# A change to a kernel

A Trainium2 kernel in raw Bass. Each change is traced through the code before it is run; then its result is given, and at the end why.

## The inputs

From the reference program:

~~~python
D_MODEL = 1024
BATCH = 1
SEQ = 128
DEPTH = 1
DEC_BATCH = 1
DEC_SEQ = 512
PAST_LEN = 128
GRID_W = 64
Q_BLOCK = 128
ROPE_THETA = 10000.0
LN_EPS = 1e-5
A_HEADS = 8
A_HEAD_DIM = 64
A_V_DIM = 2 * A_HEAD_DIM
B_HEADS = 16
B_KV_HEADS = 4
B_HEAD_DIM = 64
A_QK_W = A_HEADS * 2 * A_HEAD_DIM
A_V_W = A_HEADS * A_V_DIM
B_Q_W = B_HEADS * B_HEAD_DIM
B_KV_W = B_KV_HEADS * B_HEAD_DIM
IN_SPLITS = (A_QK_W, A_QK_W, A_V_W, B_Q_W, B_KV_W, B_KV_W, D_MODEL, D_MODEL)
IN_W = sum(IN_SPLITS)
IN_OFFSETS = [sum(IN_SPLITS[:i + 1]) for i in range(len(IN_SPLITS) - 1)]
N_GROUPS = 4
EXPERTS_PER_GROUP = 4
N_EXPERTS = N_GROUPS * EXPERTS_PER_GROUP
TOP_K_FINE = 2
EXPERT_FF = 512
DEEPNORM_ALPHA = (2 * DEPTH) ** 0.25
DEEPNORM_BETA = (8 * DEPTH) ** -0.25
kernel_name = "hybrid_diffattn_gqa_hiermoe_prefix_ctx_step"
~~~

The reference program's inputs, by name, type and shape:

~~~text
x_prompt: float32 [1, 128, 1024]
x_sample: float32 [1, 512, 1024]
cache_a_k: float32 [1, 1, 128, 8, 2, 64]
cache_a_v: float32 [1, 1, 128, 8, 128]
cache_b_k: float32 [1, 1, 128, 4, 64]
cache_b_v: float32 [1, 1, 128, 4, 64]
c: float32 [1, 1024]
c_ctx: float32 [1024]
w_ada: float32 [1, 1024, 6144]
b_ada: float32 [1, 6144]
w_in: float32 [1, 1024, 6656]
lambda_q1: float32 [1, 64]
lambda_k1: float32 [1, 64]
lambda_q2: float32 [1, 64]
lambda_k2: float32 [1, 64]
a_subln_g: float32 [1, 128]
b_q_g: float32 [1, 64]
b_k_g: float32 [1, 64]
w_br_a: float32 [1, 1024, 1024]
w_br_b: float32 [1, 1024, 1024]
w_o: float32 [1, 1024, 1024]
ln1_g: float32 [1, 1024]
ln1_b: float32 [1, 1024]
w_coarse: float32 [1, 1024, 4]
b_coarse: float32 [1, 4]
w_fine: float32 [1, 1024, 16]
b_fine: float32 [1, 16]
w_gate_up: float32 [1, 16, 1024, 1024]
w_down: float32 [1, 16, 512, 1024]
ln2_g: float32 [1, 1024]
ln2_b: float32 [1, 1024]
~~~

## The kernel

This version passes the check below. Parts that the changes do not touch are left out, as marked.

~~~python
import math
from contextlib import ExitStack
import numpy as np
import concourse.bass as bass
from concourse import mybir
F32 = mybir.dt.float32
F32R = mybir.dt.float32r
I32 = mybir.dt.int32
U32 = mybir.dt.uint32
ACT = mybir.ActivationFunctionType
ALU = mybir.AluOpType
AX = mybir.AxisListType
P = 128
D = 1024
KD = D // P
N_LAT = 512
N_CTX = 128
TL = N_LAT // P
NT = TL + 1
PROMPT = TL
GRID_W = 64
HD = 64
# ... lines 23 to 26 left out
NE = 16
# ... lines 28 to 32 left out
ALPHA = 2 ** 0.25
SCALE = HD ** -0.5
LAMBDA_INIT = 0.8 - 0.6 * math.exp(0.0)
CW = 512
# ... lines 37 to 45 left out
OVER = (PAIRS - NE) // P
TILES = NE + OVER
MORE = TILES - NE
# ... lines 49 to 54 stand in the diff
    for _ in range(3):
        link(dve.tensor_tensor(half, y, y, ALU.mult))
        link(dve.scalar_tensor_tensor(half, half, -0.5, v, ALU.mult, ALU.mult))
        link(dve.scalar_tensor_tensor(y, half, 1.5, y, ALU.add, ALU.mult))
def rsqrt_column(dve, link, y, v, t, shifted):
    link(dve.tensor_scalar(shifted, v.bitcast(I32), 1, None, ALU.logical_shift_right))
# ... lines 61 to 66 left out
    def link(ins):
        count[0] += 1
        ins.then_inc(sem, 1)
        eng.wait_ge(sem, count[0])
    return link
def over(ap, n, shape):
    return ap.unsqueeze(n).to_broadcast(shape)
def hybrid_step(nc, t):
    with ExitStack() as ctx:
        def sb(name, shape, dt=F32, stack=ctx):
            return stack.enter_context(nc.sbuf_tensor(name, shape, dt))
        def sem(name):
            return ctx.enter_context(nc.semaphore(name))
        def dram(name, shape, dt=F32):
            return nc.dram_tensor(name, shape, dt, kind="Internal").ap()
        pair = [ctx.enter_context(nc.psum_tensor(f"psum_pair{i}", [P, 2 * CW], F32)) for i in range(4)]
        q_scr = dram("q_transposed", (MAPS_A + B_HEADS, P, NT * P))
        k_scr = dram("k_transposed", (MAPS_A + B_KV, P, KCOL))
        va_scr = dram("values_a", (P, NT, D))
        vb_scr = dram("values_b", (P, NT, B_KV * HD))
        gate_scr = dram("gate_tanh", (NT, P, 2 * D))
# ... lines 88 to 101 stand in the diff
        w_raw = sb("w_raw", [P, NC_CH, 2, CW])
        w_parts = [sb("w_parts0", [P, 2, NC_CH, 2, CW], F32R)]
        sx = ExitStack()
# ... lines 105 to 117 left out
        tr_ready = sem("turned_ready")
# ... lines 119 to 164 left out
        N_TR = n
# ... lines 166 to 177 left out
        for i, (kind, b, ci, tt) in enumerate(units):
# ... lines 179 to 224 left out
        s3a = ExitStack()
        bundles = [(0, h) for h in range(A_HEADS)] + [(1, g) for g in range(B_KV)]
        sr = ExitStack()
        ada_ring = sb("ada_raw", [P, NC_CH, 2, CW], F32, sr)
        sr.close()
# ... lines 230 to 235 stand in the diff
        mod_parts = sb("mod_parts", [P, 2, CW], F32, s12)
        cond_cols = sb("cond_columns", [P, KD, 32], F32, s12)
        bias12 = sb("ada_bias", [N_ADA, CW], F32, s12)
        cache = sb("cache_k", [P, D + B_KV * HD], F32, s12)
        cosd = sb("rope_cos", [P, TL, HD], F32, s12)
        sind = sb("rope_sin", [P, TL, HD // 2], F32, s12)
        nsin = sb("rope_minus_sin", [P, TL, HD // 2], F32, s12)
        g_q = sb("b_q_gain", [P, HD], F32, s12)
        g_k = sb("b_k_gain", [P, HD], F32, s12)
# ... lines 245 to 275 left out
        PR, RR = 4, 16
# ... lines 277 to 317 left out
        def copy_turned(eng, copy, j):
# ... lines 319 to 322 left out
            dst = ptb[:, j % 2].rearrange("p k q -> p (k q)")[:, 0:w]
            copy(dst, pair[2][:, 0:w]).then_inc(pt_full[j % 2], 1)
        def load_qk(eng, bi, done):
# ... lines 326 to 330 left out
            for g in range(2):
                for part in range(2):
                    eng.dma_start(ktb[s][HD * part:HD * part + HD, 0:nk, g].bitcast(F32),
                                  k_scr[mk:mk + nk, HD * g:HD * g + HD].rearrange("m p q -> p m q")).then_inc(done, 16)
        def load_v(eng, bi, done):
            kind, h = bundles[bi]
            s, w = bi % 2, HD if kind else P
            eng.dma_start(vb[s][:, 0:NT, 0:w], (vb_scr if kind else va_scr)[:, :, w * h:w * h + w]).then_inc(done, 16)
            eng.dma_start(vb[s][:, NT, 0:w], t["cache_b_v"][0, 0, :, h] if kind else t["cache_a_v"][0, 0, :, h]).then_inc(done, 16)
        s4 = ExitStack()
# ... lines 341 to 355 stand in the diff
        rs4 = sb("row_rstd", [P, 1], F32, s4)
        hf4 = sb("row_root_step", [P, 1], F32, s4)
        sh4 = sb("row_shift", [P, 1], I32, s4)
        before = sb("earlier_tokens", [P, P], F32, s4)
        ones = sb("ones", [P, P], F32, s4)
        tab = sb("tables", [P, TAB_W], F32, s4)
        s4a = ExitStack()
        ot_hi.append(sb("oB_turned_hi", [P, KD, NT * P], F32R, s4a))
        ot_lo.append(sb("oB_turned_lo", [P, KD, NT * P], F32R, s4a))
# ... lines 365 to 376 left out
        yb = sb("y_rows", [P, 2, D], F32, s4b)
        xr = sb("x_rows", [P, 2, D], F32, s4b)
        ln1 = sb("ln1_gain_bias", [P, 2, D], F32, s4b)
        bc = sb("mod_rows", [P, 2, 3, D], F32, s4b)
        h2t = sb("h2_turned", [P, KD, P], F32, s4b)
        w_rt = sb("router_weights", [P, KD, NG + NE], F32, s4b)
        b_rt = sb("router_bias", [P, NG + NE], F32, s4b)
        s4b.close()
# ... lines 385 to 391 stand in the diff
        zv = sb("z_var", [P, NT], F32, s7)
        zr = sb("z_rstd", [P, NT], F32, s7)
        zn = sb("z_shift", [P, NT], F32, s7)
        zt = sb("z_root_step", [P, 1], F32, s7)
        zi = sb("z_root_bits", [P, 1], I32, s7)
        s7.close()
# ... lines 398 to 421 left out
        s6 = ExitStack()
        hi_c = sb("w_hi_c", [P, NC_CH, 2, CW], F32R, s6)
        lo_c = sb("w_lo_c", [P, NC_CH, 2, CW], F32R, s6)
        xs = sb("expert_in", [P, D], F32, s6)
        xt_hi = sb("expert_in_hi", [P, KD, P], F32R, s6)
        xt_lo = sb("expert_in_lo", [P, KD, P], F32R, s6)
        th = sb("gate_tanh_rows", [P, FF], F32, s6)
        ac = sb("expert_hidden", [P, FF], F32, s6)
# ... lines 430 to 435 stand in the diff
        ones_done = sem("ones_done")
# ... lines 437 to 443 stand in the diff
        xl_done = sem("expert_in_split")
        moe_used = sem("moe_chunks_used")
# ... lines 446 to 453 left out
        y_copied = sem("expert_out_copied")
        y_st = sem("expert_out_stored")
        y_free = sem("expert_out_free")
# ... lines 457 to 463 stand in the diff
        zn_done = sem("z_normed")
        zg_done = sem("z_scaled")
# ... lines 466 to 472 stand in the diff
            return ((w_raw, raw_in, NB), (raw_b, raw_b_in, 0), (raw_c, raw_c_in, 0))[place][0][:, c]
        def landed(place, turn, c):
# ... lines 475 to 513 left out
        x4_in = [sem(f"x_rows_in{i}") for i in range(2)]
        ya_done = sem("y_normed")
        x1_done = sem("x1_done")
# ... lines 517 to 524 stand in the diff
                tail_no["wo", tt, 0], tail_no["wo", tt, 1] = n, n + 1
                n += 2
            if tt >= 2:
# ... lines 528 to 533 left out
        N_PJ2, N_TR2 = n, N_TR + 4 * NT
# ... lines 535 to 538 left out
        def _(sp):
# ... lines 540 to 546 left out
            def ada_weights(ci):
                if ci >= 2 and ci != 4:
                    sp.wait_ge(pj_ready, pj_no[ada_unit[ci - 2 if ci < 4 else ci - 1]] + 1)
                for c in range(NC_CH):
                    dst, done, _ = ada_place(ci, c)
                    sp.dma_start(dst, ada_chunk(ci, c)).then_inc(done, 16)
# ... lines 553 to 558 left out
            for i, name in enumerate(("lambda_q1", "lambda_k1", "lambda_q2", "lambda_k2")):
                sp.dma_start(lam_in[:, i], t[name][0:1, :].to_broadcast([P, HD])).then_inc(lam_in_s, 16)
# ... lines 561 to 563 left out
            sp.dma_start(g_q[:], t["b_q_g"][0:1, :].to_broadcast([P, HD])).then_inc(cache_in, 16)
            sp.dma_start(g_k[:], t["b_k_g"][0:1, :].to_broadcast([P, HD])).then_inc(cache_in, 16)
            sp.dma_start(cache[:, 0:D], t["cache_a_k"][0, 0].rearrange("s h n d -> s (h n d)")).then_inc(cache_in, 16)
            sp.dma_start(cache[:, D:], t["cache_b_k"][0, 0].rearrange("s h d -> s (h d)")).then_inc(cache_in, 16)
            for tt in range(NT):
                dst = t["y_prompt"][0] if tt == PROMPT else t["y_sample"][0, tt * P:(tt + 1) * P]
                sp.dma_start(dst, t["ln2_b"][0:1, :].to_broadcast([P, D])).then_inc(out_cleared, 16)
# ... lines 571 to 596 left out
            for i, m in enumerate((2, 3, 4)):
                for cnd in range(2):
                    sp.dma_start(bc[:, cnd, i], mod_scr[cnd:cnd + 1, m * D:(m + 1) * D].to_broadcast([P, D])).then_inc(
# ... lines 600 to 606 left out
                sp.dma_start(w_raw[:, c], expert_chunk(0, 0, c)).then_inc(raw_in[c], 16)
            sp.wait_ge(pj_ready, last_no[NB - 1] + 1)
            for c in range(NC_CH):
# ... lines 610 to 615 stand in the diff
                for c in range(NC_CH):
                    sp.wait_ge(lo_done, NC_CH * (NB + q - 3) + c + 1)
                    sp.dma_start(landing(place, c), expert_chunk(bass.ds(e, 1), r, c).rearrange("p o k n -> p (o k) n")).then_inc(
                        landed(place, 0, c)[0], 16)
            sp.wait_ge(route_done, 1)
            middle = middle_tiles(sp)
            with sp.Fori(0, middle) as i:
# ... lines 623 to 625 left out
            expert_in(up_block(middle + 1), middle + 1, 1)
            expert_in(down_block(middle), middle, 2)
# ... lines 628 to 634 stand in the diff
            def split_hi(b):
                for c in range(NC_CH):
# ... lines 637 to 641 left out
                    act.copy(w_parts[b % 2][:, 0, c], w_raw[:, c]).then_inc(hi_done, 1)
            def after(i):
                kind = units[i][0]
                for j, n in zip(tst_no.get(i, []), tr_no[i]):
                    act.wait_ge(tr_ready, n + 1)
# ... lines 647 to 649 left out
                    act.activation(tst[:, j % TST, 0:nm].rearrange("p m q -> p (m q)"), turned(n)[:, 0:nm * P],
                                   ACT.Copy, scale=SCALE if kind in ("q", "bq") else 1.0).then_inc(tr_free[n % 2], 1)
            def post(i):
                kind, b, ci, tt = units[i]
                if kind == "ada":
                    act.wait_ge(pj_ready, pj_no[i] + 1)
                    if ci >= 2:
                        prev = [q for q, u in enumerate(units) if u[0] == "ada" and u[2] == ci - 2][0]
                        act.wait_ge(tr_ready, tr_no[prev][0] + 1)
                    act.copy(mod_parts[:, ci % 2], bank(pj_no[i])).then_inc(pj_free[pj_no[i] % 4], 1)
                elif kind in ("v", "g", "bkv"):
# ... lines 661 to 664 left out
                    if kind == "g":
                        act.activation(vst[:, j % 2], bank(n), ACT.Tanh, scale=0.5).then_inc(pj_free[n % 4], 1)
                    elif kind == "v":
                        act.copy(vst[:, j % 2], bank(n)).then_inc(pj_free[n % 4], 1)
                    else:
                        act.copy(vst[:, j % 2, 0:256], bank(n)[:, 256:512]).then_inc(v_out, 1)
# ... lines 671 to 679 left out
            act.activation(cond_t[:], cond[:], ACT.Tanh, scale=0.5).then_inc(cond_silu, 1)
            post(0)
            post(1)
            for k in range(KD):
                n = H_GROUP0 + k
                act.wait_ge(tr_ready, n + 1)
                act.copy(h_mod[:, k], turned(n)[:, 0:NT * P]).then_inc(tr_free[n % 2], 1)
# ... lines 687 to 689 left out
            for c in range(NC_CH):
                act.wait_ge(raw_in[c], 16)
                act.copy(w_parts[0][:, 0, c], w_raw[:, c]).then_inc(hi_done, 1)
                for k in (2 * c, 2 * c + 1):
                    act.wait_ge(tr_free[k % 2], (H_GROUP0 + k) // 2 + 1)
                    act.activation(h_mod[:, k, 0:N_LAT], h_mod[:, k, 0:N_LAT], ACT.Identity,
                                   bias=mod_t[:, k, 1:2], scale=mod_t[:, KD + k, 1:2])
                    act.activation(h_mod[:, k, N_LAT:], h_mod[:, k, N_LAT:], ACT.Identity,
                                   bias=mod_t[:, k, 0:1], scale=mod_t[:, KD + k, 0:1]).then_inc(hm_done, 1)
# ... lines 699 to 708 left out
            for j in range(NJ + 2):
                if j < NJ:
                    for m in [m for m in range(jobs[j][4], NM) if maps[m][0] == j]:
# ... lines 712 to 718 left out
                        act.activation(pbuf[:, m % PR, 0:w], spair(m)[:, 0:w], ACT.Exp, bias=nmax[:, m % RR:m % RR + 1],
                                       accum_out=rsum[:, m % RR:m % RR + 1]).then_inc(e_done, 1)
                if 2 <= j and not copied_by_dve(j - 2):
                    copy_turned(act, act.copy, j - 2)
            def load_o(z):
                if z < 2 * NT:
                    if z >= OS:
                        act.wait_ge(tr_ready, TR_O + z - OS + 1)
# ... lines 727 to 730 left out
                    act.dma_start(oin[:, z % OS], o_scr[tt, :, c0:c0 + D]).then_inc(o_in[z % OS], 16)
# ... lines 732 to 737 left out
            def round_o(z):
                n = TR_O + z
                cols = slice((z % NT) * P, (z % NT + 1) * P)
                act.wait_ge(tr_ready, n + 1)
# ... lines 742 to 744 left out
                act.activation(ot_hi[z // NT][:, :, cols], src, ACT.Copy,
                               scale=gcol[:] if z < NT else 1.0).then_inc(oh_done, 1)
            def round_merged(tt):
                n = TR_M + tt
                act.wait_ge(tr_ready, n + 1)
                act.activation(ot_hi[0][:, :, tt * P:(tt + 1) * P], turned(n)[:].rearrange("p (k q) -> p k q", q=P),
                               ACT.Copy, scale=0.5).then_inc(mh_done, 1)
# ... lines 752 to 770 left out
            for tt in range(NT):
                n = TR_H + tt
                act.wait_ge(tr_ready, n + 1)
                if tt:
                    act.wait_ge(pj_ready, tail_no["L", tt - 1] + 1)
                act.copy(h2t[:].rearrange("p k q -> p (k q)"), turned(n)[:]).then_inc(tr_free[n % 2], 1)
            act.wait_ge(exp_in, 1)
            act.activation(ee[:], ex[:], ACT.Exp).then_inc(exp_out, 1)
            for sm in (xh_done, th_done, ah_done, y_copied):
                act.nop().then_inc(sm, OFF)
            def split_hi_moe(block):
                q, place, turn = block
                for c in range(NC_CH):
# ... lines 784 to 786 left out
                    act.copy(expert_hi(place, c), landing(place, c)).then_inc(hi_done, 1)
            def round_x(tile):
                act.wait_ge(x_turned, tile + 1 + OFF)
                act.copy(xt_hi[:].rearrange("p k q -> p (k q)"), pair[1][:]).then_inc(xh_done, 1)
            def gate_tanh(tile, q):
                act.wait_ge(moe_used, used(q + 1))
                act.wait_ge(hid_done, tile + OFF)
                act.activation(th[:], pair[0][:, 0:FF], ACT.Tanh, scale=0.5).then_inc(th_done, 1)
# ... lines 795 to 801 stand in the diff
                               scale=0.5).then_inc(ah_done, 1)
            act.wait_ge(pj_ready, last_no[NB - 1] + 1)
            split_hi_moe((0, 0, 0))
            split_hi_moe((1, 1, 0))
            act.wait_ge(route_done, 1)
            middle = middle_tiles(act)
# ... lines 808 to 822 left out
            split_hi_moe(down_block(middle))
            gate_tanh(middle + 1, gate_block(middle + 1)[0])
            split_hi_moe(last_block(middle + 1))
# ... lines 826 to 849 stand in the diff
            def split_lo(b):
                for c in range(NC_CH):
# ... lines 852 to 854 left out
            def split_heads(i, src, nh):
                j = hl_no[i]
                if j >= 2:
                    dve.wait_ge(tr_ready, tr_no[hl_users[j - 2]][-1] + 1)
# ... lines 859 to 863 left out
            def rope(x, nh, tt, free):
# ... lines 865 to 867 left out
                xs = x.rearrange("p (m d) -> p m d", m=nh)
# ... lines 869 to 880 left out
            def post(i):
# ... lines 882 to 908 left out
                elif kind in ("bq", "bkv"):
# ... lines 910 to 920 left out
                    dve.tensor_tensor(qn[:, 0:w].rearrange(s3, d=HD), bank(n)[:, 0:w].rearrange(s3, d=HD),
                                      over(rs8[:, 0:nh], 2, [P, nh, HD]), ALU.mult).then_inc(pj_free[n % 4], 1)
                    dve.wait_ge(pj_free[n % 4], n // 4 + 1)
                    if kind == "bkv" and tt == PROMPT:
                        s = pst_no[i]
                        dve.wait_ge(pst_st[s % 2], 16 * (s // 2))
                        dst = pst[:, s % 2, 0:w]
                    else:
                        dst = qn[:, 0:w]
# ... lines 930 to 936 left out
            def after(i):
# ... lines 938 to 941 left out
                dve.wait_ge(tr_ready, n + 1)
                if ci < 4:
                    dst = mod_t[:, 4 * ci:4 * ci + 4].rearrange("p k c -> p (k c)")
                    if ci < 2:
                        dve.tensor_copy(dst, turned(n)[:, 0:8]).then_inc(tr_free[n % 2], 1)
                    else:
                        dve.tensor_scalar(dst, turned(n)[:, 0:8], 1.0, None, ALU.add).then_inc(tr_free[n % 2], 1)
                    dve.wait_ge(tr_free[n % 2], n // 2 + 1)
                    dve.nop().then_inc(mod_done, 1)
# ... lines 951 to 961 left out
            dve.tensor_copy(pick_rows[:], over(ident[0:N_ADA, 0:N_ADA], 2, [N_ADA, N_ADA, 2])).then_inc(pick_done, 1)
# ... lines 963 to 995 left out
            dve.tensor_reduce(lam_s[:], lam_in[:, 0:4:2], AX.X, ALU.add).then_inc(lam_sem, 1)
# ... lines 997 to 1033 left out
            def norm_o(z):
# ... lines 1035 to 1041 left out
                dve.tensor_tensor(o, o, over(ors[:], 2, [P, A_HEADS, P]), ALU.mult).then_inc(on_done, 1)
# ... lines 1043 to 1057 left out
            def merge(v):
# ... lines 1059 to 1067 left out
                    dve.tensor_tensor(part, part, gated[:], ALU.add).then_inc(mg_done, 1)
                else:
                    dve.nop().then_inc(mg_done, 1)
# ... lines 1071 to 1077 stand in the diff
            for v in range(4 * NT):
                if v < 2 * NT:
                    rest_o(v)
# ... lines 1081 to 1096 left out
            def row_norm(src, dst, factor, shift, done):
# ... lines 1098 to 1102 left out
                dve.scalar_tensor_tensor(dst, dst, rs4[:], shift, ALU.mult, ALU.add).then_inc(sm, 1)
                dve.wait_ge(sm, val)
            def first_norm(tt):
                cnd = 0 if tt == PROMPT else 1
                y = yb[:, tt % 2]
                if tt >= 2:
                    dve.wait_ge(x1_st[tt % 2], 16 * (tt // 2))
# ... lines 1110 to 1145 left out
            dve.wait_ge(h2_done, NT)
            dve.wait_ge(x1_st[0], 16 * 3)
            dve.wait_ge(x1_st[1], 16 * 2)
# ... lines 1149 to 1166 left out
            for i in range(2):
                link(dve.tensor_tensor(choice[i][:], over(oh_g[:], 3, [P, NT, NG, EPG]),
                                       over(pk[i][:], 2, [P, NT, NG, EPG]), ALU.mult))
            pick = [x[:].rearrange("p t g e -> p t (g e)") for x in choice]
            dve.tensor_tensor(mask[:], pick[0], pick[1], ALU.add).then_inc(mask_done, 1)
# ... lines 1172 to 1177 stand in the diff
            tile_sum = pair[0][:, NT * NE:2 * NT * NE].rearrange("p (t e) -> p t e", e=NE)
            link(dve.tensor_copy(posn[:, 0:NT].rearrange("p t e -> p (t e)"), pair[0][:, 0:NT * NE]))
# ... lines 1180 to 1196 left out
            link(dve.scalar_tensor_tensor(p16, pos, float(P), over(v2[:], 1, [P, NT, NE]), ALU.is_ge, ALU.mult))
            link(dve.tensor_tensor(pos, pos, p16, ALU.add))
            link(dve.tensor_tensor(pos, pos, over(v1, 1, [P, NT, NE]), ALU.add))
            for i in range(2):
# ... lines 1201 to 1206 stand in the diff
                                   over(tab[:, T_MORE:T_MORE + MORE], 2, [P, MORE, NE]), ALU.is_le))
            link(dve.tensor_reduce(cf[:, 1 + NE:], cle[:], AX.X, ALU.add))
            link(dve.tensor_scalar(cf[:, 1 + NE:], cf[:, 1 + NE:], float(NE - 1), None, ALU.min))
            dve.tensor_copy(ctl[:], cf[:]).then_inc(route_done, 1)
            for sm in (xl_done, silu_done, hid_done, al_done):
                dve.nop().then_inc(sm, OFF)
# ... lines 1213 to 1218 left out
            def rest_x(tile):
                dve.wait_ge(xh_done, tile + 1 + OFF)
                dve.tensor_tensor(xt_lo[:].rearrange("p k q -> p (k q)"), pair[1][:],
                                  xt_hi[:].rearrange("p k q -> p (k q)").bitcast(F32), ALU.subtract).then_inc(xl_done, 1)
            def silu(tile):
                dve.wait_ge(th_done, tile + 1 + OFF)
                dve.wait_ge(aturned, tile + OFF)
                dve.scalar_tensor_tensor(ac[:], th[:], 1.0, pair[0][:, 0:FF], ALU.add, ALU.mult).then_inc(silu_done, 1)
            def times_up(tile, q):
                dve.wait_ge(moe_used, used(q + 1))
                dve.wait_ge(silu_done, tile + 1 + OFF)
                dve.tensor_tensor(ac[:], ac[:], pair[0][:, FF:], ALU.mult).then_inc(hid_done, 1)
            def rest_hidden(tile):
                dve.wait_ge(ah_done, tile + 1 + OFF)
# ... lines 1233 to 1238 stand in the diff
            split_lo_moe((1, 1, 0))
            split_lo_moe(gate_block(1))
# ... lines 1241 to 1254 left out
            split_lo_moe(down_block(middle))
            silu(middle + 1)
            split_lo_moe(last_block(middle + 1))
            times_up(middle + 1, up_block(middle + 1)[0])
            rest_hidden(middle + 1)
# ... lines 1260 to 1270 stand in the diff
                dve.wait_ge(zq_done, tt + 1)
                link(dve.tensor_scalar(zv[:, c], zq[:, c], 1.0 / D, EPS, ALU.mult, ALU.add))
                rsqrt_column(dve, link, zr[:, c], zv[:, c], zt[:], zi[:])
# ... lines 1274 to 1281 stand in the diff
                if tt >= 2:
                    gain_z(tt - 2)
# ... lines 1284 to 1286 left out
        def _(pe):
# ... lines 1288 to 1323 left out
            def turn(i):
                kind, b, ci, tt = units[i]
                if kind == "ada":
# ... lines 1327 to 1340 left out
                    last.then_inc(tr_ready, 1)
# ... lines 1342 to 1351 left out
                last.then_inc(tr_ready, 1)
# ... lines 1353 to 1360 left out
            for k in range(KD):
# ... lines 1362 to 1365 left out
                last.then_inc(tr_ready, 1)
# ... lines 1367 to 1426 left out
            def turn_rows(n, src):
# ... lines 1428 to 1430 left out
                last.then_inc(tr_ready, 1)
# ... lines 1432 to 1450 left out
            for v in range(4 * NT):
# ... lines 1452 to 1459 left out
                three_passes(bank(n), ot_hi[br][:, :, cols], ot_lo[br][:, :, cols], b, KD).then_inc(pj_ready, 1)
# ... lines 1461 to 1465 left out
            for tt in range(NT + 2):
                if tt < NT:
                    for h in range(2):
# ... lines 1469 to 1474 left out
                        three_passes(bank(n), ot_hi[0][:, :, cols], ot_lo[0][:, :, cols], b, KD).then_inc(pj_ready, 1)
                if tt >= 2:
                    q = tt - 2
                    pe.wait_ge(s4b_in, 6 * 16)
                    pe.wait_ge(h2_done, q + 1)
# ... lines 1480 to 1491 left out
            for i in range(2):
                pe.wait_ge(tr_free[i], (N_TR2 + 1 - i) // 2)
# ... lines 1494 to 1497 left out
            for sm in (x_turned, moe_used, aturned):
                pe.nop().then_inc(sm, OFF)
            def turn_x(tile):
                pe.wait_ge(xs_in, 16 * (tile + 1))
                for k in range(KD):
                    last = pe.transpose(pair[1][:, k * P:(k + 1) * P], xs[:, k * P:(k + 1) * P], ident[:])
                last.then_inc(x_turned, 1)
            def half_of_hidden(tile, block, r):
                q, place, _ = block
                if r == 0:
                    pe.wait_ge(xl_done, tile + 1 + OFF)
                    pe.wait_ge(hid_done, tile + OFF)
# ... lines 1510 to 1519 left out
            def down(tile, block):
                q, place, _ = block
                pe.wait_ge(al_done, tile + 1 + OFF)
                pe.wait_ge(y_copied, tile + OFF)
# ... lines 1524 to 1533 left out
            def turn_hidden(tile):
                pe.wait_ge(hid_done, tile + 1 + OFF)
# ... lines 1536 to 1538 left out
            pe.wait_ge(route_done, 1)
            middle = middle_tiles(pe)
# ... lines 1541 to 1557 left out
        def _(pool):
# ... lines 1559 to 1578 left out
            def store_prompt_k(i):
                kind, b, ci, tt = units[i]
                s = pst_no[i]
                if kind == "k":
                    pool.wait_ge(pj_free[pj_no[i] % 4], pj_no[i] // 4 + 1)
                    dst = t["new_a_k"][0, 0].rearrange("s h n d -> s (h n d)")[:, (ci - 2) * CW:(ci - 1) * CW]
                    pool.dma_start(dst, pst[:, s % 2]).then_inc(pst_st[s % 2], 16)
# ... lines 1586 to 1589 left out
            def store_turned(i):
# ... lines 1591 to 1594 left out
                if kind in ("q", "bq"):
                    m0, nm = (8 * ci if kind == "q" else MAPS_A + 8 * (ci - 6)), 8
                    dst = q_scr[m0:m0 + nm, :, tt * P:(tt + 1) * P]
                else:
                    m0, nm = {"k": (8 * (ci - 2), 8), "ck": (8 * ci, 8)}.get(kind, (MAPS_A, B_KV))
                    dst = k_scr[m0:m0 + nm, :, key_col(tt):key_col(tt) + P]
                pool.dma_start(dst.rearrange("m p q -> p m q"), tst[:, j % TST, 0:nm]).then_inc(st, 16)
            def after(i):
# ... lines 1603 to 1605 left out
                if i in ms_no:
                    n, m = tr_no[i][0], ms_no[i]
                    pool.wait_ge(tr_free[n % 2], n // 2 + 1)
                    pool.dma_start(mod_scr[:, ci * CW:(ci + 1) * CW], mst[:, m % 2]).then_inc(ms_st[m % 2], 16)
# ... lines 1610 to 1629 left out
            pool.wait_ge(h_done, KD)
# ... lines 1631 to 1643 left out
            def load_gate(v):
                if v >= 2:
                    pool.wait_ge(mg_done, v - 1)
                c0 = (v // NT % 2) * D + (v // (2 * NT)) * CW
# ... lines 1648 to 1650 left out
            pool.dma_start(before[:], t["k_before"]).then_inc(tab_in, 16)
            pool.dma_start(tab[:], t["k_tab"][0:1, :].to_broadcast([P, TAB_W])).then_inc(tab_in, 16)
# ... lines 1653 to 1661 stand in the diff
                pool.dma_start(ln1[:, i], t["ln1_b" if i else "ln1_g"][0:1, :].to_broadcast([P, D])).then_inc(s4b_in, 16)
            for w, b, c0, c1 in (("w_coarse", "b_coarse", 0, NG), ("w_fine", "b_fine", NG, NG + NE)):
                pool.dma_start(w_rt[:, :, c0:c1], t[w][0].rearrange("(k p) n -> p k n", p=P)).then_inc(s4b_in, 16)
                pool.dma_start(b_rt[:, c0:c1], t[b][0:1, :].to_broadcast([P, c1 - c0])).then_inc(s4b_in, 16)
            pool.wait_ge(s4b_in, 6 * 16)
# ... lines 1667 to 1714 stand in the diff
                pool.wait_ge(zg_done, tt + 1)
                pool.dma_start(dst, ya[:, tt], accum_op=ALU.add).then_inc(out_st, 16)
# ... lines 1717 to 1726 left out
def shape_constants():
# ... lines 1728 to 1730 left out
    rows = np.repeat(np.arange(N_LAT // GRID_W, dtype=f), GRID_W)
# ... lines 1732 to 1763 left out
~~~

## The check

Each version is built for the chip and then run in the instruction-level simulator with its race detector on. The run must end, and the outputs must be finite and agree with the reference within bounds. A version can fail by a data race, a semaphore race, a deadlock, NaN or inf, wrong values, a read of memory that it has not written, or a refusal by the build. The simulator fills memory that was never written with NaN and refuses most reads of bytes that still belong to an earlier tile.

## Change 1, to the kernel above

~~~diff
--- before.py
+++ after.py
@@ -49,6 +49,8 @@
 T_TRI, T_ROW, T_PRI, T_PAIR, T_TILE, T_MORE = np.cumsum([0, NE * NE, NE, NG, MORE // 2, TILES]).tolist()
 TAB_W = T_MORE + MORE
 OFF = 3
+TCOLS = 32
+NOBODY = 4096
 def rsqrt(dve, link, y, v, half, shifted):
     link(dve.tensor_scalar(shifted, v.bitcast(I32), 1, None, ALU.logical_shift_right))
     link(dve.tensor_scalar(y.bitcast(I32), shifted, -1.0, float(RSQRT_MAGIC), ALU.mult, ALU.add))
@@ -88,14 +90,15 @@
         mod_scr = dram("modulation", (2, 6 * D))
         o_scr = dram("attention_out", (NT, P, 2 * D))
         x1_scr = dram("x_after_ln1", (NT, P, D))
-        slots_scr = dram("expert_rows", ((TILES + 1) * P, D))
+        table_scr = dram("slot_table", (P * TCOLS, 4), U32)
+        h2_scr = dram("h2_rows", (NT * P, D))
+        pair_scr = dram("pair_rows", (2 * NT * P, D))
         ident = sb("identity", [P, P])
         pick_cols = sb("pick_cols", [P, 2])
         pick_rows = sb("pick_rows", [N_ADA, N_ADA, 2])
         cond = sb("cond", [P, KD, 2])
         cond_t = sb("cond_tanh", [P, KD, 2])
         mod_t = sb("mod_transposed", [P, 2 * KD, 2])
-        lam_in = sb("lambda_vectors", [P, 4, HD])
         lam_s = sb("lambda_sums", [P, 2])
         lam_e = sb("lambda_exps", [P, 2])
         nlam = sb("minus_lambda", [P, 1])
@@ -230,6 +233,7 @@
         qtb = [sb("q_bundle0", [P, REP, NT * P], F32R, s3a)]
         ktb = [sb("k_bundle0", [P, 2, 2, KCOL], F32R, s3a)]
         vb = [sb("v_bundle0", [P, NT + 1, P], F32, s3a)]
+        lam_in = sb("lambda_vectors", [P, 4, HD], F32, s3a)
         s12 = ExitStack()
         h_hi = sb("h_hi", [P, KD, NT * P], F32R, s12)
         h_lo = sb("h_lo", [P, KD, NT * P], F32R, s12)
@@ -341,15 +345,20 @@
         sw = ExitStack()
         raw_b = sb("w_raw_b", [P, NC_CH, 2, CW], F32, sw)
         raw_c = sb("w_raw_c", [P, NC_CH, 2, CW], F32, sw)
+        x1_b = sb("x1_rows_b", [P, 2, D], F32, sw)
         sw.close()
         ot_hi = [sb("oA_turned_hi", [P, KD, NT * P], F32R, s4)]
         ot_lo = [sb("oA_turned_lo", [P, KD, NT * P], F32R, s4)]
         rows = sb("rows", [P, NT, D], F32, s4)
         logit = sb("logits", [P, NT, NG + NE], F32, s4)
         slot_i = sb("slot_of_pair", [P, NT, 2], U32, s4)
-        pair_w = sb("weight_of_pair", [P, NT, 2], F32, s4)
+        words = sb("words_of_pair", [P, NT, 2, 4], U32, s4)
+        pair_w = words[:, :, :, 2].bitcast(F32)
+        pos_bits = sb("position_bits", [P, NT, 2], U32, s4)
+        table = sb("words_of_slot", [P, TCOLS, 4], U32, s4)
+        row_now = sb("rows_wanted", [P, 1], U32, s4)
+        out_now = sb("rows_written", [P, 4], U32, s4)
         ctl = sb("control", [P, 1 + TILES], I32, s4)
-        zero = sb("zeros", [P, P], F32, s4)
         st4 = sb("row_stats", [P, 12], F32, s4)
         mv4 = sb("row_mean_var", [P, 2], F32, s4)
         va4 = sb("row_var", [P, 1], F32, s4)
@@ -385,7 +394,6 @@
         s7 = ExitStack()
         ya = sb("first_expert_rows", [P, NT, D], F32, s7)
         yc = sb("second_expert_rows", [P, NT, D], F32, s7)
-        xq = sb("x1_rows", [P, NT, D], F32, s7)
         zs = sb("z_sums", [P, NT], F32, s7)
         zm = sb("z_minus_mean", [P, NT], F32, s7)
         zq = sb("z_squares", [P, NT], F32, s7)
@@ -430,6 +438,7 @@
         at_hi = sb("hidden_hi", [P, KF, P], F32R, s6)
         at_lo = sb("hidden_lo", [P, KF, P], F32R, s6)
         yo = sb("expert_out_rows", [P, D], F32, s6)
+        x1_c = sb("x1_rows_c", [P, D], F32, s6)
         s6.close()
         exp_in = sem("route_exp_in")
         exp_out = sem("route_exp_out")
@@ -437,7 +446,14 @@
         mask_done = sem("mask_done")
         pre_done = sem("positions_done")
         route_done = sem("route_done")
-        scat_st = sem("rows_scattered")
+        slot_done = sem("slots_done")
+        words_set = sem("pair_words_set")
+        blank_st = sem("slot_table_cleared")
+        scat_st = sem("slot_words_scattered")
+        table_in = sem("slot_table_in")
+        h2_st = sem("h2_stored")
+        xs_clear = sem("expert_in_cleared")
+        row_set = sem("rows_wanted_set")
         xs_in = sem("expert_in")
         x_turned = sem("expert_in_turned")
         xh_done = sem("expert_in_hi_done")
@@ -457,7 +473,6 @@
         s7_in = sem("gate2_in")
         y_in = [sem(f"pair_rows_in{i}") for i in range(NT)]
         x7_in = [sem(f"x1_rows_in{i}") for i in range(NT)]
-        w_first = sem("first_rows_weighted")
         z_done = sem("z_done")
         zq_done = sem("z_squares_done")
         zr_done = sem("z_rstd_done")
@@ -466,7 +481,8 @@
         out_cleared = sem("out_set_to_bias")
         out_st = sem("out_stored")
         moe_over = sem("moe_over")
-        ln2, g2 = rows[:, 0:2], rows[:, 2:4]
+        ln2_g, g2 = rows[:, 0], rows[:, 1:3]
+        xq = [rows[:, 3], rows[:, 4], x1_b[:, 0], x1_b[:, 1], x1_c[:]]
         w_gu = t["w_gate_up"][0].rearrange("e (k p) n -> p e k n", p=P)
         w_dn = t["w_down"][0].rearrange("e (k p) n -> p e k n", p=P)
         def landing(place, c):
@@ -517,8 +533,6 @@
         x1_st = [sem(f"x1_stored{i}") for i in range(2)]
         h2_done = sem("h2_done")
         h2t_done = sem("h2_turned_done")
-        zero_done = sem("zeros_set")
-        zero_st = sem("expert_rows_cleared")
         tail_no, n = {}, N_PJ + 4 * NT
         for tt in range(NT + 2):
             if tt < NT:
@@ -610,6 +624,12 @@
                 sp.dma_start(raw_b[:, c], expert_chunk(0, 1, c)).then_inc(raw_b_in[c], 16)
             for c in range(NC_CH):
                 sp.dma_start(raw_c[:, c], expert_chunk(1, 0, c)).then_inc(raw_c_in[c], 16)
+            sp.wait_ge(tr_ready, N_TR2)
+            sp.wait_ge(h2_st, 16 * NT)
+            sp.wait_ge(x1_st[0], 16 * 3)
+            sp.wait_ge(x1_st[1], 16 * 2)
+            for tt in range(NT):
+                sp.dma_start(xq[tt], x1_scr[tt]).then_inc(x7_in[tt], 16)
             def expert_in(block, tile, r):
                 q, place, _ = block
                 e = sp.value_load(ctl[0:1, bass.ds(1 + tile, 1)], min_val=0, max_val=NE - 1)
@@ -628,7 +648,8 @@
             expert_in(last_block(middle + 1), middle + 1, 2)
             sp.wait_ge(moe_over, 1)
             for tt in range(NT):
-                sp.dma_start(xq[:, tt], x1_scr[tt]).then_inc(x7_in[tt], 16)
+                sp.dma_start(ya[:, tt], pair_scr[tt * P:(tt + 1) * P]).then_inc(y_in[tt], 16)
+                sp.dma_start(yc[:, tt], pair_scr[(NT + tt) * P:(NT + tt + 1) * P]).then_inc(y_in[tt], 16)
             sp.wait_ge(out_st, 16 * NT)
         @block.scalar
         def _(act):
@@ -795,7 +816,7 @@
             def take_out(tile, q):
                 act.wait_ge(moe_used, used(q + 1))
                 act.wait_ge(y_free, tile + OFF)
-                act.copy(yo[:], pair[3][:]).then_inc(y_copied, 1)
+                act.activation(yo[:], pair[3][:], ACT.Copy, scale=out_now[:, 2:3].bitcast(F32)).then_inc(y_copied, 1)
             def round_hidden(tile):
                 act.wait_ge(aturned, tile + 1 + OFF)
                 act.activation(at_hi[:].rearrange("p k q -> p (k q)"), pair[2][:, 0:FF], ACT.Copy,
@@ -826,24 +847,19 @@
             take_out(middle, down_block(middle)[0])
             round_hidden(middle + 1)
             take_out(middle + 1, last_block(middle + 1)[0])
-            def weight_first(tt):
-                act.wait_ge(y_in[tt], 32)
-                act.activation(ya[:, tt], ya[:, tt], ACT.Copy, scale=pair_w[:, tt, 0:1]).then_inc(w_first, 1)
             def square_z(tt):
                 act.wait_ge(z_done, tt + 1)
                 act.activation(yc[:, tt], ya[:, tt], ACT.Square, bias=zm[:, tt:tt + 1],
                                accum_out=zq[:, tt:tt + 1]).then_inc(zq_done, 1)
             def norm_z(tt):
                 act.wait_ge(zr_done, tt + 1)
-                act.activation(xq[:, tt], ya[:, tt], ACT.Identity, bias=zn[:, tt:tt + 1],
+                act.activation(yc[:, tt], ya[:, tt], ACT.Identity, bias=zn[:, tt:tt + 1],
                                scale=zr[:, tt:tt + 1]).then_inc(zn_done, 1)
-            for tt in range(NT + 2):
+            for tt in range(NT + 1):
                 if tt < NT:
-                    weight_first(tt)
-                if 1 <= tt <= NT:
-                    square_z(tt - 1)
-                if tt >= 2:
-                    norm_z(tt - 2)
+                    square_z(tt)
+                if tt:
+                    norm_z(tt - 1)
         @block.vector
         def _(dve):
             link = chain(dve, dve_link)
@@ -1071,7 +1087,6 @@
                 dve.wait_ge(mg_done, v + 1)
             norm_o(0)
             dve.wait_ge(pv_ready, NJ)
-            dve.memset(zero[:], 0.0).then_inc(zero_done, 1)
             dve.wait_ge(gcol_in, 16)
             dve.tensor_scalar(gcol[:], gcol[:], 1.0 - LAMBDA_INIT, None, ALU.mult).then_inc(gcol_done, 1)
             dve.wait_ge(gcol_done, 1)
@@ -1172,6 +1187,7 @@
             dve.wait_ge(exp_out, 1)
             link(dve.tensor_reduce(den[:], ee[:, :, 0:NG], AX.X, ALU.add))
             link(dve.scalar_tensor_tensor(den[:], ee[:, :, NG], 1.0, den[:], ALU.add, ALU.mult))
+            dve.wait_ge(words_set, 2)
             link(dve.reciprocal(pair_w[:, :, 0], den[:]))
             link(dve.tensor_tensor(pair_w[:, :, 1], pair_w[:, :, 0], ee[:, :, NG], ALU.mult))
             dve.wait_ge(pre_done, 1)
@@ -1201,6 +1217,9 @@
                 link(dve.tensor_tensor(p16, pos, pick[i], ALU.mult))
                 link(dve.tensor_reduce(slotf[:, :, i], p16, AX.X, ALU.add))
             link(dve.tensor_copy(slot_i[:], slotf[:]))
+            link(dve.tensor_scalar(pos_bits[:], slot_i[:], P - 1, 5, ALU.bitwise_and, ALU.logical_shift_left))
+            link(dve.tensor_scalar(slot_i[:], slot_i[:], 7, None, ALU.logical_shift_right))
+            dve.tensor_tensor(slot_i[:], slot_i[:], pos_bits[:], ALU.bitwise_or).then_inc(slot_done, 1)
             link(dve.tensor_scalar(cf[:, 0:1], ovc[:, NE - 1:NE], float(NE - 2), None, ALU.add))
             link(dve.tensor_copy(cf[:, 1:1 + TILES], tab[:, T_TILE:T_TILE + TILES]))
             link(dve.tensor_tensor(cle[:], over(ovc[:], 1, [P, MORE, NE]),
@@ -1233,6 +1252,7 @@
                 dve.scalar_tensor_tensor(at_lo[:].rearrange("p k q -> p (k q)"), pair[2][:, 0:FF], 0.5,
                                          at_hi[:].rearrange("p k q -> p (k q)").bitcast(F32),
                                          ALU.mult, ALU.subtract).then_inc(al_done, 1)
+            dve.memset(xs[:], 0.0).then_inc(xs_clear, 1)
             dve.wait_ge(route_done, 1)
             middle = middle_tiles(dve)
             split_lo_moe((0, 0, 0))
@@ -1260,11 +1280,11 @@
             def combine(tt):
                 cnd = 0 if tt == PROMPT else 1
                 y = ya[:, tt]
-                dve.wait_ge(w_first, tt + 1)
-                link(dve.scalar_tensor_tensor(y, yc[:, tt], pair_w[:, tt, 1:2], y, ALU.mult, ALU.add))
+                dve.wait_ge(y_in[tt], 32)
+                link(dve.tensor_tensor(y, y, yc[:, tt], ALU.add))
                 link(dve.tensor_tensor(y, y, g2[:, cnd], ALU.mult))
                 dve.wait_ge(x7_in[tt], 16)
-                link(dve.scalar_tensor_tensor(y, xq[:, tt], ALPHA, y, ALU.mult, ALU.add, accum_out=zs[:, tt:tt + 1]))
+                link(dve.scalar_tensor_tensor(y, xq[tt], ALPHA, y, ALU.mult, ALU.add, accum_out=zs[:, tt:tt + 1]))
                 dve.tensor_scalar(zm[:, tt:tt + 1], zs[:, tt:tt + 1], -1.0 / D, None, ALU.mult).then_inc(z_done, 1)
             def root_z(tt):
                 c = slice(tt, tt + 1)
@@ -1274,8 +1294,8 @@
                 dve.tensor_tensor(zn[:, c], zm[:, c], zr[:, c], ALU.mult).then_inc(zr_done, 1)
             def gain_z(tt):
                 dve.wait_ge(zn_done, tt + 1)
-                dve.tensor_tensor(ya[:, tt], xq[:, tt], ln2[:, 0], ALU.mult).then_inc(zg_done, 1)
-            dve.wait_ge(s7_in, 64)
+                dve.tensor_tensor(ya[:, tt], yc[:, tt], ln2_g, ALU.mult).then_inc(zg_done, 1)
+            dve.wait_ge(s7_in, 48)
             for tt in range(NT + 2):
                 if tt < NT:
                     combine(tt)
@@ -1653,9 +1673,11 @@
             for v in range(4 * NT - 2):
                 load_gate(v + 2)
                 if v == 0:
-                    pool.wait_ge(zero_done, 1)
-                for i in range(2 * v, min(2 * v + 2, TILES + 1)):
-                    pool.dma_start(slots_scr[i * P:(i + 1) * P].rearrange("p (k c) -> p k c", c=P), over(zero[:], 1, [P, KD, P])).then_inc(zero_st, 16)
+                    pool.iota(words[:, :, :, 0], [[P, NT], [NT * P, 2]], base=0, channel_multiplier=1).then_inc(words_set, 1)
+                    pool.iota(words[:, :, :, 1], [[P, NT], [0, 2]], base=0, channel_multiplier=1).then_inc(words_set, 1)
+                    pool.iota(table[:], [[0, TCOLS], [0, 4]], base=NOBODY, channel_multiplier=0).then_inc(words_set, 1)
+                    pool.wait_ge(words_set, 3)
+                    pool.dma_start(table_scr.rearrange("(p n) w -> p n w", n=TCOLS), table[:]).then_inc(blank_st, 16)
             pool.wait_ge(mg_done, 4 * NT)
             pool.wait_ge(pj_ready, N_PJ + 4 * NT)
             for i in range(2):
@@ -1667,48 +1689,54 @@
             for tt in range(NT):
                 pool.wait_ge(x1_done, tt + 1)
                 pool.dma_start(x1_scr[tt], yb[:, tt % 2]).then_inc(x1_st[tt % 2], 16)
-            pool.wait_ge(h2_done, NT)
+                pool.wait_ge(h2_done, tt + 1)
+                pool.dma_start(h2_scr[tt * P:(tt + 1) * P], rows[:, tt]).then_inc(h2_st, 16)
             pool.wait_ge(x1_st[0], 48)
             pool.wait_ge(x1_st[1], 32)
-            pool.wait_ge(route_done, 1)
-            pool.wait_ge(zero_st, 16 * (TILES + 1))
+            pool.wait_ge(h2_st, 16 * NT)
+            pool.wait_ge(tr_ready, N_TR2)
+            pool.dma_start(ln2_g, t["ln2_g"][0:1, :].to_broadcast([P, D])).then_inc(s7_in, 16)
+            for c in range(2):
+                pool.dma_start(g2[:, c], mod_scr[c:c + 1, 5 * D:6 * D].to_broadcast([P, D])).then_inc(s7_in, 16)
+            pool.wait_ge(blank_st, 16)
+            pool.wait_ge(slot_done, 1)
             for tt in range(NT):
                 for c in range(2):
-                    pool.indirect_dma_start(out=slots_scr, out_offset=bass.IndirectOffsetOnAxis(ap=slot_i[:, tt, c:c + 1], axis=0),
-                                            in_=rows[:, tt], in_offset=None).then_inc(scat_st, 16)
+                    pool.indirect_dma_start(out=table_scr, out_offset=bass.IndirectOffsetOnAxis(ap=slot_i[:, tt, c:c + 1], axis=0),
+                                            in_=words[:, tt, c], in_offset=None).then_inc(scat_st, 16)
+            pool.wait_ge(scat_st, 16 * 2 * NT)
+            pool.dma_start(table[:], table_scr.rearrange("(p n) w -> p n w", n=TCOLS)).then_inc(table_in, 16)
+            pool.wait_ge(route_done, 1)
             middle = middle_tiles(pool)
-            pool.nop().then_inc(y_free, OFF)
-            pool.wait_ge(scat_st, 16 * 2 * NT)
-            slot_tiles = slots_scr.rearrange("(n p) c -> n p c", p=P)
-            pool.dma_start(xs[:], slot_tiles[0]).then_inc(xs_in, 16)
-            for c in range(2):
-                pool.dma_start(g2[:, c], mod_scr[c:c + 1, 5 * D:6 * D].to_broadcast([P, D])).then_inc(s7_in, 16)
-                pool.dma_start(ln2[:, c], t["ln2_b" if c else "ln2_g"][0:1, :].to_broadcast([P, D])).then_inc(s7_in, 16)
-            def load_rows(tile):
-                pool.wait_ge(x_turned, tile + OFF)
-                pool.dma_start(xs[:], slot_tiles[bass.ds(tile, 1)].rearrange("o p c -> (o p) c")).then_inc(xs_in, 16)
-            def store_rows(tile, more):
+            pool.wait_ge(xs_clear, 1)
+            pool.wait_ge(table_in, 16)
+            def gather(who):
+                pool.indirect_dma_start(out=xs[:], out_offset=None, in_=h2_scr, in_offset=bass.IndirectOffsetOnAxis(ap=who, axis=0),
+                                        bounds_check=NT * P - 1, oob_is_err=False).then_inc(xs_in, 16)
+            gather(table[:, 0, 1:2])
+            pool.tensor_copy(out_now[:], table[:, 0]).then_inc(y_free, OFF)
+            def store_rows(tile, left):
                 pool.wait_ge(y_copied, tile + 1 + OFF)
-                pool.dma_start(slot_tiles[bass.ds(tile, 1)].rearrange("o p c -> (o p) c"), yo[:]).then_inc(y_st, 16)
-                if more:
-                    load_rows(tile + 3)
+                pool.indirect_dma_start(out=pair_scr, out_offset=bass.IndirectOffsetOnAxis(ap=out_now[:, 0:1], axis=0), in_=yo[:],
+                                        in_offset=None, bounds_check=2 * NT * P - 1, oob_is_err=False).then_inc(y_st, 16)
+                if left > 1:
+                    pool.wait_ge(x_turned, tile + 3 + OFF)
+                    pool.tensor_copy(row_now[:], table[:, bass.ds(tile + 3, 1), 1]).then_inc(row_set, 1)
+                    pool.wait_ge(row_set, tile + 1)
+                    gather(row_now[:])
                 pool.wait_ge(y_st, 16 * (tile + 1))
-                pool.nop().then_inc(y_free, 1)
+                if left:
+                    pool.tensor_copy(out_now[:], table[:, bass.ds(tile + 1, 1)].rearrange("p o w -> p (o w)")).then_inc(y_free, 1)
             for tile in (1, 2):
                 pool.wait_ge(x_turned, tile + OFF)
-                pool.dma_start(xs[:], slot_tiles[tile]).then_inc(xs_in, 16)
+                gather(table[:, tile, 1:2])
             with pool.Fori(0, middle) as i:
-                store_rows(i, True)
-            store_rows(middle, False)
-            store_rows(middle + 1, False)
+                store_rows(i, 2)
+            store_rows(middle, 1)
+            pool.wait_ge(y_free, middle + 1 + OFF)
+            store_rows(middle + 1, 0)
             pool.wait_ge(xs_in, 16 * (middle + 3))
             pool.nop().then_inc(moe_over, 1)
-            def gather(tt):
-                for c, dst in enumerate((ya, yc)):
-                    pool.indirect_dma_start(out=dst[:, tt], out_offset=None, in_=slots_scr,
-                                            in_offset=bass.IndirectOffsetOnAxis(ap=slot_i[:, tt, c:c + 1], axis=0)).then_inc(y_in[tt], 16)
-            for tt in range(NT):
-                gather(tt)
             pool.wait_ge(out_cleared, 16 * NT)
             for tt in range(NT):
                 dst = t["y_prompt"][0] if tt == PROMPT else t["y_sample"][0, tt * P:(tt + 1) * P]
~~~

### Trace

1. Hunks in order.
- TCOLS=32 and NOBODY=4096 are new.
- DRAM: `slots_scr` goes; `table_scr` (4096x4 U32), `h2_scr` (640xD) and `pair_scr` (1280xD) come.
- `lam_in` moves to s3a.
- `x1_b` joins sw. `words`, `pos_bits`, `table`, `row_now` and `out_now` join s4, where `zero` leaves. s7 loses `xq`, and s6 gains `x1_c`.
- Semaphores: slot_done, words_set, blank_st, table_in, h2_st, xs_clear and row_set come; w_first, zero_done and zero_st go.
- `ln2_g`, `g2` and two `xq` rows alias `rows`.
- SP loads x1 early and `ya`/`yc` late. ACT scales in take_out and drops weight_first. DVE makes table indices and clears `xs`. Pool does iotas, table scatter, h2 gathers and pair scatters.

2. `lam_in` in s3a. The closed `ada_ring` takes 16 KiB at that base (4 chunks x 2 x 512 x 4, with NC_CH=4 as the split over 8 k-groups shows). With REP=4, `qtb` takes 4x640x4 = 10240 bytes, and ktb follows with 2x2x768x4 = 12288. lam_in stands after those and `vb`, beyond the ring. s12 comes above it while s3a stays open. The permanent area shrinks by the same 2 KiB, so the s12 peak does not grow.

3. When are `words` and `table` first written? At v=0, after `load_gate(2)`, which waits `mg_done` 1. DVE reaches merge(0) only after `pv_ready, NJ`. Three iotas raise words_set to 3. DVE waits 2 before writing word 2, and the Pool increments come from one queue. The guards before `before[:]` are left out, and so are the last attention stores; the printed lines show no conflict.

4. Who writes each word? Word 0 is p+128tt+640c, word 1 is p+128tt, and word 2 is `pair_w`, by reciprocal and multiply. Word 3 has no writer in the new lines. Yet `in_=words[:, tt, c]` moves all four, `table` carries word 3 back, and `out_now[:]` copies it. Does a consumer use it? Only columns 0 and 2 of out_now and column 1 of table are used, so no output depends on it. The remaining question is whether the simulator objects. `words` stands past ot_hi[0] and ot_lo[0] (40 KiB) and `rows` (20 KiB), about 60 KiB above the s3a base. That is likely ground written earlier by phase buffers such as h_hi or h_lo, and the type is integer. It may not be NaN-filled, but this remains an open risk.

5. Index arithmetic. PAIRS is 1280, so OVER=(1280-16)//128=9 and TILES=25. Slot s becomes (s&127)*32 + (s>>7). For slot 129 that is 32+1 = 33, which `(p n) w` reads as partition 1, column 1. The largest is 127*32+24 = 4088, below 4096. DVE bit operations take raw immediates, as the Trainium skill says in its page on DVE scalar operands, raw-bit mode and state. Each step before the OR is linked, and the OR raises slot_done, which Pool awaits. Slots are distinct, so one scatter has no repeated destination.

6. The table path. blank_st is awaited before the scatters, scat_st 160 before the reload into `table`, and table_in before the first gather. `table` is thus free of its blanking DMA. pair_w is linked before slot_done, so Pool sees word 2.

7. `h2_scr`. Pool alternates the x1 store with `h2_done, tt+1`. Could this close a cycle? first_norm(2) needs x1_st[0]=16, issued before any h2 wait. first_norm(3) needs the store of row 1, which waits h2_done 1. DVE would have to emit h2(0) after first_norm(3) for a deadlock at that wait; the order is left out, but PE takes h2 of q=tt-2 within its own pipeline. No printed line makes a cycle.

8. Aliases in `rows`. Pool overwrites rows 0..2 after h2_st 80 and `tr_ready, N_TR2`; SP overwrites 3 and 4 after the same. That covers PE's transposes and the stores. s7_in counts 3x16 = 48, matching DVE.

9. `x1_b`. raw_b and raw_c take 32 KiB, so x1_b stands at 32..40 KiB, exactly the tail of ot_lo[0] (20..40). The last wo matmul precedes the last H transpose in PE order, and its tr_ready is awaited.

10. `x1_c`. In s6 the earlier tiles are 16+16+4+4+4+2+2+2+2+4 = 56 KiB, so it occupies 56..60. The last logit matmul still reads h2t and w_rt after tr_ready N_TR2, so do they lie there? s4b has 8+8+8+24+4 KiB plus about 0.7 KiB, ending below 53 KiB if its base is that of s6. The pool's wait on `mg_done` 4NT before filling it fits that base. Routing temporaries are small, though their placement is left out. s7 without xq ends just past 40 KiB, clear of x1_c.

11. `xs` is cleared by DVE after routing; Pool waits xs_clear 1. Skipped rows (4096 > 639) then keep finite values. Empty slots have scale bits 4096, a tiny finite number, and their scatter is skipped, 4096 > 1279.

12. First loop trip, tile 0. y_free is 3, so ACT's take_out(0) passes; it reads out_now and raises y_copied to 4. Pool scatters, then waits x_turned 6, meaning PE has turned tile 2, hence gather 2 has landed and row_now is free. Copying column 3 raises row_set to 1, awaited before gather. y_st 16 precedes the next out_now copy, which raises y_free to 4. A middle trip at tile 7 waits x_turned 13, row_set 8 and y_st 128. The offset copy is ordered before the next scatter through ACT's y_free wait and y_copied.

13. Ends. With middle=23 the last prefetched column is 25, still NOBODY and below 32. store_rows(23, 1) leaves y_free at 27, and the explicit wait is 24+3 = 27. The final store waits y_st. xs_in is 16*(3+middle), equal to the wait. Then moe_over releases SP.

14. Final phase. All 1280 pair rows were scattered once. SP raises each y_in by 32, and combine waits it. Square and norm_z write yc after z_done and zr_done; gain_z reads yc and writes ya after zn_done. No waiter on w_first or zero_done remains.

15. Operand rules. Pool touches only SBUF. ACT's pointer scale is [P,1] fp32. If Pool's U32 copy went through fp32, a weight would lose about six low bits, small against usual bounds, while indices below 2^24 survive.

16. Weighing: no ordering fault appears. The riskiest new access is the scatter of `words` with its unset fourth word (G if the simulator objects); next come x1_c's unseen neighbours. For the reused xs and row_now, `pool.wait_ge(x_turned, tile + 3 + OFF)` closes the hazard. A pass is the likelier forecast.

Verdict before the run: it passes the check (chance of passing: 63 in 100).

### Result

The version read memory that it had not written, or went out of bounds.

~~~text
RuntimeError: Attempt to read data for sbuf tensor words_of_pair (id: 76) accessed memory that's potentially conflicting with
  - p_unnormed (line 79, 
~~~

## Trying a fix

Step 4 found it: word 3 of `words` (`words_of_pair`) has no writer, yet the scatter's `in_=words[:, tt, c]` reads it. The message adds only whose bytes remain there, those of `p_unnormed`; its tail is cut. An iota must fill word 3 before `words_set` is awaited.

~~~diff
--- before.py
+++ after.py
@@ -1676,6 +1676,7 @@
                     pool.iota(words[:, :, :, 0], [[P, NT], [NT * P, 2]], base=0, channel_multiplier=1).then_inc(words_set, 1)
                     pool.iota(words[:, :, :, 1], [[P, NT], [0, 2]], base=0, channel_multiplier=1).then_inc(words_set, 1)
+                    pool.iota(words[:, :, :, 3], [[0, NT], [0, 2]], base=0, channel_multiplier=0).then_inc(words_set, 1)
                     pool.iota(table[:], [[0, TCOLS], [0, 4]], base=NOBODY, channel_multiplier=0).then_inc(words_set, 1)
-                    pool.wait_ge(words_set, 3)
+                    pool.wait_ge(words_set, 4)
                     pool.dma_start(table_scr.rearrange("(p n) w -> p n w", n=TCOLS), table[:]).then_inc(blank_st, 16)
             pool.wait_ge(mg_done, 4 * NT)
~~~

Every word the scatter reads now has a writer: iotas for words 0, 1 and 3, DVE for word 2. Pool's wait rises to 4, so all iotas end before any DMA; DVE's wait for 2 stays valid, since it writes only word 2. No space is added. The main risk is a later fault that this early stop hid, such as in the gathers or the neighbours of `x1_c`. Chance of passing: 73 in 100.

The patched version passed the check.

The pass confirms that word 3 was the refused read and that no later fault that the check finds stood behind it; the patched version was not run on a chip. The patch cures the unwritten read and gives up nothing of the change; the outputs never used that word. Two wordings are too strong: "before `words_set` is awaited" need only be before the scatter, and "before any DMA" holds only for those after the wait, since the DMA into `before[:]`, for one, is issued ahead of the iotas.

## Why change 1 failed

The deciding rule is the check's own: the simulator "refuses most reads of bytes that still belong to an earlier tile". A byte changes owner when the new tile writes it, so filling the words beside it does not free word 3. Before the change the scatter's source was `rows[:, tt]`, whole rows of finished data, and `pair_w` was a tile of its own without a padding word.

By the code a chip would not be harmed by this: word 3 travels to `table_scr`, `table` and `out_now`, whose consumers use columns 0 and 2 of `out_now` and column 1 of `table`. No chip run shows it.

The trace in hindsight. Step 4 found the place, then asked whether an output depends on the word, and supposed that ground already written by "phase buffers such as h_hi or h_lo", with an integer type, might escape. That tested only the NaN fill. The check as printed has a second rule, against bytes of an earlier tile, and memory reused from an earlier phase is exactly what it covers. Earlier use of the ground, which step 4 called likely, was thus a reason to expect a refusal, not a way out.

Step 6 says that `pair_w` is linked before `slot_done`, so Pool sees word 2, which is true but leaves word 3 aside. Step 2 gives the size of `lam_in` as 2 KiB; `[P, 4, HD]` in fp32 is 4 x 64 x 4 = 1024 bytes, so it is 1 KiB, and the step's conclusion stands because the same amount leaves the permanent area. Step 16 ranked the access first among risks, yet forecast a pass. The recounts in steps 5, 9, 10, 12 and 13 hold: 4088, 40 KiB, 56 KiB, and 27 for `y_free`. The patched version passed with those lines unchanged.

To carry over. When a change packs fields into one record tile and a DMA or another instruction reads whole records, check that every word of the record has a writer, the padding word included. Under this check, ground reused from an earlier tile makes most reads of an unwritten word a refusal, whether or not an output uses the word.
